# A change to a kernel

A Trainium2 kernel in raw Bass. Each change is traced through the code before it is run; then its result is given, and at the end why.

## The inputs

From the reference program:

~~~python
D_MODEL = 1024
BATCH = 1
SEQ = 512
DEPTH = 1
MEM_LEN = 256
N_HEADS_MLA = 8
QK_NOPE_DIM = 64
QK_ROPE_DIM = 32
QK_HEAD_DIM = QK_NOPE_DIM + QK_ROPE_DIM
V_HEAD_DIM = 64
Q_LORA_RANK = 3 * D_MODEL // 8
KV_LORA_RANK = D_MODEL // 4
MLA_WIDTH = N_HEADS_MLA * V_HEAD_DIM
CONV_WIDTH = D_MODEL // 2
CONV_K = 3
N_HEADS_MEM = 4
MEM_HEAD_DIM = 128
MEM_WIDTH = N_HEADS_MEM * MEM_HEAD_DIM
N_BRANCH = 3
ROPE_BASE = 10000.0
Q_BLOCK = 128
EPS = 1e-6
IN_SIZES = (Q_LORA_RANK, KV_LORA_RANK, QK_ROPE_DIM,
            CONV_WIDTH, CONV_WIDTH, CONV_WIDTH,
            MEM_WIDTH,
            MLA_WIDTH, CONV_WIDTH, MEM_WIDTH,
            N_BRANCH * D_MODEL)
IN_WIDTH = sum(IN_SIZES)
HEAD_DIM = 64
N_FOX_HEADS = 8
N_DIL_HEADS = 8
FOX_WIDTH = N_FOX_HEADS * HEAD_DIM
DIL_WIDTH = N_DIL_HEADS * HEAD_DIM
MIX_WIDTH = FOX_WIDTH + DIL_WIDTH
IN_WIDTH_2 = 3 * FOX_WIDTH + N_FOX_HEADS + 3 * DIL_WIDTH
DILATION_PATTERNS = ((128, 1), (512, 4), (2048, 16))
RMS_EPS = 1e-6
def setup_inputs(seed=0):
    out = dict(first_inputs(seed))
    for name, value in second_inputs(seed + 1).items():
        if name != "x":
            out[name + "_2"] = value
    return out
def setup_inputs(seed=0):
    import zlib
    import numpy as np
    out = dict(_drawn_inputs(seed))
    spreads = {}
    factors = {'q_norm_g': 5.464,
     'kv_norm_g': 4.503,
     'q_head_g': 5.471,
     'k_head_g': 5.435,
     'mem_norm_g': 4.305,
     'mem_q_g': 5.167,
     'mem_k_g': 5.284,
     'conv_b': 3.089,
     'norm1_g_2': 4.041,
     'b_forget_2': 50.408,
     'norm2_g_2': 2.898}
    for name, (base, spread) in spreads.items():
        noise = np.random.default_rng([zlib.crc32(name.encode()), seed]).standard_normal(out[name].shape)
        drawn = base * np.exp(spread * noise) if base else spread * noise
        out[name] = __import__('jax').numpy.asarray(drawn.astype(out[name].dtype))
    for name, factor in factors.items():
        out[name] = (out[name] * factor).astype(out[name].dtype)
    return out
~~~

## The kernel

This version passes the check below. Parts that the changes do not touch are left out, as marked.

~~~python
from contextlib import ExitStack
import numpy as np
import concourse.bass as bass
from concourse import mybir
F32 = mybir.dt.float32
F32R = mybir.dt.float32r
BF16 = mybir.dt.bfloat16
U32 = mybir.dt.uint32
I32 = mybir.dt.int32
ALU = mybir.AluOpType
ACT = mybir.ActivationFunctionType
AX = mybir.AxisListType
P = 128
D = 1024
KD = D // P
T = 512
TB = T // P
MEM = 256
MB = MEM // P
HEADS = 8
QL, KVL = 3, 2
NOPE, ROPE = 64, 32
QKD = NOPE + ROPE
HALF = ROPE // 2
DH = 64
# ... lines 26 to 28 left out
TOPK = 16
NT = 128
DENSE = 3
TD = DENSE * P
# ... lines 33 to 40 left out
NS = 96
NL = NT - NS
ROUNDS = NT // 4
PEER_HEADS = 8
NKEYS = 128
NEG = -1e30
BIG = 3.0e38
# ... lines 48 to 54 left out
CN = {}
# ... lines 56 to 62 left out
LOADS = []
PROJ = []
STEPS = []
# ... lines 66 to 68 left out
def build_schedule():
# ... lines 70 to 74 left out
    def proj(kind, i, loads, temp=False):
# ... lines 76 to 88 left out
    def tile(kind, i, k, m, temp=False):
        return proj(kind, i, [load(kind, i, k * m)], temp)
# ... lines 91 to 94 left out
    def part(n, k0, k1):
        STEPS.append(("part", n, k0, k1))
    def side_by_side(kind):
        n = len(PROJ)
        for k in range(KD - 2):
            part(n, k, k + 1)
            part(n + 1, k, k + 1)
        for i in range(2):
            tile(kind, i, KD, P)
# ... lines 104 to 123 left out
        tile("lat", i, KD, P)
# ... lines 125 to 133 left out
    L = load("uv", 0, KVL * 512)
    for tb in range(TB):
# ... lines 136 to 139 left out
        key = {"qm": "mq", "mk": "mk"}[pairs[n][0]] + str(pairs[n][1]) if n >= 0 else None
# ... lines 141 to 148 left out
        for tb in range(MB):
# ... lines 150 to 255 left out
        post("res", f, [tile("wo", f, KD, P, True)])
# ... lines 257 to 263 left out
    tile("v2", 0, 2, T)
    post("forget", 0, [tile("wf", 0, KD, 8, True)])
    for i in range(1, 8):
        tile("v2", i, 2, T)
# ... lines 268 to 329 left out
    for f in range(KD):
        if f in first_parts:
            STEPS.append(("proj", first_parts[f]))
# ... lines 333 to 352 stand in the diff
def norm_shape(key):
    if key in ("x", "x2", "h2"):
        return KD, D, T
    if key == "mem":
        return KD, D, MEM
# ... lines 358 to 366 left out
def program(nc, t_in, out):
    build_schedule()
    ctx = ExitStack()
    with ctx:
        def sem(name):
            return ctx.enter_context(nc.semaphore(name))
        LOW = 2 * KD * T + NKEEP + NCOLS + NCOLS % 2 + 640 + 24 + 3 * T + 2 + 2 * T
        HH = LOW + 16384
        SB = HH + 12288 + 24 * T
        def place(name, off, shape, dt):
            with nc.sbuf_tensor(name + "_before", [P, off], F32) if off else ExitStack():
                with nc.sbuf_tensor(name, [P] + shape, dt) as buffer:
                    return buffer
        low = place("low", 0, [LOW], F32)
        blocks = place("blocks", LOW, [SB - LOW], F32)
        TAIL = LOW + 16384 + 4096
        staged = place("staged", LOW, [16384], F32)
        tail = place("tail", TAIL, [SB - TAIL], F32)
        def region(off, n, k=None, of=None):
            at, base = of or ((low, 0) if off < LOW else (blocks, LOW))
            v = at[:, off - base:off - base + n]
            return v if k is None else v.rearrange("p (k n) -> p k n", k=k)
        xT = region(0, 4096, KD)
# ... lines 390 to 400 left out
        nmx, rsum, rinv = region(o, 8), region(o + 8, 8), region(o + 16, 8)
# ... lines 402 to 411 left out
        spare_off = o
        o += 2 * T
        assert o == LOW
        NW = 5
# ... lines 416 to 420 left out
        NQ = 3
        sq = region(o, NQ * T, NQ)
        o += NQ * T
        rs = region(o, T)
# ... lines 425 to 439 left out
        sinT = region(o + 2 * T, T)
        qm1 = region(o + 3 * T, 2 * T, 2)
        mv_off = o + 3 * T
# ... lines 443 to 448 stand in the diff
        o += 12 * T
        R1 = o
        lat = region(o, 6 * T, 6)
# ... lines 452 to 459 left out
        memgate = lat[:, 0:4, :]
        cwork = zsm
        zc = region(lists_off + 2 * T, T + 2)
        assert o <= SB, o
# ... lines 464 to 470 stand in the diff
        sk = rt(8192, 2048, 16)
        cand = rt(14336, 1024)
        eq = rt(15360, 1024)
        sc = staged[:, 8192:8192 + 2 * PEER_HEADS * T].rearrange("p (i t) -> p i t", i=2 * PEER_HEADS)
        tva = rt(16384, 1024, 4).rearrange("p t (h k) -> p t h k", h=16)
        tia = rt(17408, 1024, 4).rearrange("p t (h k) -> p t h k", h=16).bitcast(U32)
        tif = rt(18432, 128)
        cs = rt(18560, 64, 4)
# ... lines 479 to 486 left out
        on_chip = staged[:, :].rearrange("p (e t) -> p e t", e=NL)
        VR = UR
        picked = rt(19856, P)
        rated = rt(19984, P)
        token = rt(20112, 4)
        gf = staged[:, 0:D]
        fss = staged[:, D:D + 16]
        fsq = staged[:, 2 * D:2 * D + 8 * T].rearrange("p (u n) -> p u n", u=8)
# ... lines 495 to 501 stand in the diff
        VB = region(R1, TB * T).rearrange("p (t h d) -> p t h d", t=TB, h=HEADS)
        mv = region(mv_off, MB * T, MB)
        PT = region(PT_off, 4 * T, 4)
        PT_odd = region(HH + 6144, 4 * T, 4)
        QB = place("queries_high", q2_off, [4, T], F32R)
        QA = place("queries_stacked", oT_off + 8 * T, [4, T], F32R)
        KA = place("keys_stacked", k2_off, [4, T], F32R)
        KB = place("keys_low", R1 + 4 * T, [4, T], F32R)
        key_bias_parts = place("key_bias_parts", mkT_off, [2, T], F32R)
        hh = place("h_high", HH, [KD, T], F32R)
        hl = place("h_low", 4096, [KD, T], F32R)
# ... lines 513 to 517 left out
        oh = (place("o_high", HH + 4096, [8, T], F32R), place("o_high_mem", PT_off, [4, T], F32R))
# ... lines 519 to 521 left out
        ones = const[:, CN["ones"]:CN["ones"] + P]
# ... lines 523 to 525 left out
        def col(name, i=0, p0=0, p1=P):
            return cols[p0:p1, COLS[name] + i:COLS[name] + i + 1]
        bank = [ctx.enter_context(nc.psum_tensor(f"bank{i}", [P, T], F32)) for i in range(8)]
        pj = [bank[0], bank[1]]
        ax = [bank[2], bank[7]]
# ... lines 531 to 537 left out
        s_x = [sem(f"x_tiles_{c}_loaded") for c in range(4)]
# ... lines 539 to 548 left out
        s_proj = sem("projections_done")
        s_evac = sem("projections_evacuated")
        s_post = sem("post_steps_done")
# ... lines 552 to 564 left out
        s_vb = sem("value_banks_done")
        s_vfree = sem("value_banks_read")
        s_rs = sem("reciprocal_roots_done")
# ... lines 568 to 582 left out
        s_kb = [sem(f"key_bias_in_buffer{i}") for i in range(4)]
        s_slopes = sem("distance_penalties_loaded")
        s_bias_high = sem("key_bias_high_parts")
# ... lines 586 to 591 stand in the diff
        s_rc = sem("scalar_chain")
        s_sk = sem("subkeys_loaded")
        s_cos = sem("angles_ready")
        s_qs = sem("key_scores_done")
        s_qe = sem("key_scores_copied")
        s_half = sem("halves_sorted")
        s_tk = sem("topk_blocks_done")
        s_kept = [sem(f"hidden_kept_slot{i}") for i in range(4)]
# ... lines 600 to 603 left out
        s_el = sem("hidden_elements_gathered")
# ... lines 605 to 611 left out
        s_hx0 = sem("first_channels_transposed")
        s_hx = sem("residual_transposed")
        s_hxc = sem("residual_copied")
# ... lines 615 to 617 left out
        s_hid = sem("hidden_done")
        s_gelu = sem("gelu_done")
# ... lines 620 to 636 left out
        NORMS = [s[1] for s in STEPS if s[0] == "norm"]
        norm_no = {k: i + 1 for i, k in enumerate(NORMS)}
# ... lines 639 to 644 left out
        pi = {(k, i): n for n, (k, i, _) in enumerate(PROJ)}
        evacuated = [not (kind == "v2" and i % 4 < 3) for kind, i, _ in PROJ]
        def ev(n):
            return sum(evacuated[:n + 1])
# ... lines 649 to 672 left out
        for L, (kind, _, _) in enumerate(LOADS):
# ... lines 674 to 676 left out
        post_no = {s[1:3]: s[4] for s in STEPS if s[0] == "post"}
        last_use = {}
        for n, (_, _, loads) in enumerate(PROJ):
# ... lines 680 to 689 left out
        for n, (kind, i, loads) in enumerate(PROJ):
# ... lines 691 to 694 left out
            elif kind in SPLIT:
# ... lines 696 to 699 left out
                if loads[0] >= NW:
                    was, c, _ = LOADS[loads[0] - NW]
# ... lines 702 to 705 left out
        UNITS = sorted(place_after, key=lambda n: (place_after[n], n))
        unit = {n: u for u, n in enumerate(UNITS)}
        split_after = {}
        for u, n in enumerate(UNITS):
            split_after.setdefault(place_after[n], []).append(u)
        assert split_after[-1] == [0, 1, 2]
        def flat(u, part):
            n = UNITS[u]
            if PROJ[n][0] in ("br", "wf"):
# ... lines 715 to 720 stand in the diff
            return KD * 8 if kind == "wf" else KD * QKD if kind == "kpe" else 4 * P if kind == "br" else KD * P
        def row_tile(tb, dh):
            return tb if dh == 0 else (tb + 1) % TB + TB
        ROW_BANKS = (2, 7, 3, 4)
# ... lines 725 to 748 left out
        def at_least(eng, sem, value):
            if not isinstance(value, int) or value > 0:
                eng.wait_ge(sem, value)
        def rounds(eng, n, body, first=False, last=False):
# ... lines 753 to 841 left out
            def tile(e, slot=None):
                slot = e % 4 if slot is None else slot
                keep(e, slot)
                load_u(e + 4, slot)
# ... lines 846 to 1004 left out
        def _(pe):
            mm = nc.tensor.matmul
# ... lines 1007 to 1010 left out
            def proj(n, part=None):
                kind, i, loads = PROJ[n]
                k_begin = begun.get(n, 0)
                k_end = part[1] if part else KD
# ... lines 1015 to 1021 stand in the diff
                    pass
                elif kind in SPLIT:
# ... lines 1024 to 1027 left out
                ps = pj[n % 2]
                w = ring[:, loads[0] % NW, :]
                def run(nk, m, rhs, N=T):
                    for k in range(k_begin, min(k_end, nk)):
                        last = mm(ps[0:m, 0:N], w[:, k * m:(k + 1) * m], rhs(k),
                                  start=(k == 0), stop=(k == nk - 1))
# ... lines 1034 to 1048 stand in the diff
                def values():
                    u = unit[n]
                    c = i % 4
# ... lines 1052 to 1054 left out
                    for tb in range(TB):
                        if i == 4:
                            if tb < TB - 1:
                                pe.wait_ge(s_vfree, tb + 1)
                            else:
                                pe.wait_ge(s_evac, ev(pi[("v2", 3)]))
                        for k in range(2):
                            t = 2 * c + k
                            if i < 4:
                                pe.wait_ge(s_hl, parts0["x2"] + t + 1)
                            for j, (part, x) in enumerate(((0, hh), (0, hl), (1, hh))):
                                last = mm(bank[3 + tb][:, :], x[:, t, tb * P:(tb + 1) * P],
# ... lines 1067 to 1071 left out
                def tok(lhs, nk, chunk):
                    for k in range(nk):
                        L = loads[k // chunk]
                        last = mm(ps[:, :], lhs(k), ring[:, L % NW, (k % chunk) * T:(k % chunk + 1) * T],
# ... lines 1076 to 1079 left out
                if kind == "v2":
                    last = values()
# ... lines 1082 to 1100 left out
            def keep_busy(i, n):
                for _ in range(n):
                    mm(ax[(i + 1) % 2][:, :], ident, const[:, 0:T], start=True, stop=True)
            def sum_squares(key, k):
                nk, width, N = norm_shape(key)
# ... lines 1106 to 1108 left out
                rows = min(width, P)
# ... lines 1110 to 1112 left out
            def rows_transposed(dh, tb, to):
                for k in range(4):
                    last = nc.tensor.transpose(to[:, k * P:(k + 1) * P], xT[:, 4 * dh + k, tb * P:(tb + 1) * P], ident)
                return last
            def norm(key):
                nk = norm_shape(key)[0]
                if key == "mem":
                    i = auxi[("norm", key)]
                    need_aux(i)
                    pe.wait_ge(s_msq, 2 * nk - 1)
                    mm(ax[i % 2][:, 0:MEM], ones, dtmp[:, 0:MEM], start=True, stop=True).then_inc(s_aux, 1)
                    return
                if key in sums:
                    i, j = auxi[("norm", key)], sq0[key] + nk - 1
                    need_aux(i)
                    if key == "x":
                        keep_busy(i, 3)
                    pe.wait_ge(s_sum, sums[key] + nk - 2)
                    mm(ax[i % 2][:, :], ones, rs, start=True, stop=False)
                    if key == "h2":
                        pe.wait_ge(s_post, post_no[("res2", 3)])
                        pe.wait_ge(s_O, O_no[12 + ATT2 - 1])
# ... lines 1135 to 1144 stand in the diff
            def rope():
                i = auxi["rope"]
                need_aux(i)
                pe.wait_ge(s_kpe, 1)
                mm(ax[i % 2][0:QKD, :], rot[0:QKD, 0:QKD], lat[0:QKD, 5, :], start=True, stop=True).then_inc(s_aux, 1)
# ... lines 1150 to 1221 left out
            for s in STEPS:
# ... lines 1223 to 1238 left out
                elif s[0] == "keys":
# ... lines 1240 to 1245 left out
                    pe.wait_ge(s_evac, ev(pi[("wq", i)]))
                    if i >= 4:
                        pe.wait_ge(s_qe, i - 3)
                    else:
                        pe.wait_ge(s_hxc, i + 1)
                    for tb in range(TB):
                        last = mm(bank[3 + i % 4][:, tb * P:(tb + 1) * P], pq[:, i % 4, tb * P:(tb + 1) * P],
                                  sk[:, i, :], start=True, stop=True)
                    last.then_inc(s_qs, 1)
            pe.wait_ge(s_qe, 2 * PEER_HEADS - 2)
            for tb in range(2, TB):
                last = rows_transposed(1, tb, bank[ROW_BANKS[tb]])
            last.then_inc(s_hx, 1)
# ... lines 1259 to 1269 stand in the diff
                pe.wait_ge(s_alo, j + 1)
                for tb in range(DENSE):
                    for wa, wv in ((0, 0), (0, 1), (1, 0)):
                        for dh in range(2):
                            done = mm(bank[2 + 2 * tb + dh][:, :], A2[:, slot, wa, tb * P:(tb + 1) * P],
                                      V2[slot // 2][:, slot % 2, wv, dh * T:(dh + 1) * T],
# ... lines 1276 to 1297 left out
        def _(act):
            chain = [0]
            table = [None]
            def A(out, in_, function, **parameters):
                if function in (ACT.Ln, ACT.Exp):
                    ln_exp_table()
                elif function not in (ACT.Square, ACT.Identity, ACT.Copy):
                    table[0] = function
                return nc.scalar.activation(out, in_, function, **parameters)
# ... lines 1307 to 1310 left out
            def link(ins):
                chain[0] += 1
                ins.then_inc(s_rc, 1)
                act.wait_ge(s_rc, chain[0])
            def cast():
              act.wait_ge(s_raw, 16)
              act.wait_ge(s_const, 16)
              for dst, name, n in ((msf, "msf", 128), (msd, "msd", 512)):
                c = CN[name] - NKEEP
                nc.scalar.copy(dst, craw[:, c:c + n]).then_inc(s_cast, 1)
              act.wait_ge(s_ct, 1)
              nc.scalar.copy(cnt, ob[:, :]).then_inc(s_cast, 1)
# ... lines 1323 to 1328 stand in the diff
                        for tb in range(TB):
                            if tb < TB - 1:
                                act.wait_ge(s_vb, (TB - 1) * (i // 4) + tb + 1)
                            else:
                                act.wait_ge(s_proj, n + 1)
                            nc.scalar.copy(V[:, tb], bank[3 + tb][:, :].rearrange("p (h d) -> p h d", h=HEADS))\
                                .then_inc(s_vfree if tb < TB - 1 else s_evac, 1)
                    return
                act.wait_ge(s_proj, n + 1)
                ps = pj[n % 2]
# ... lines 1339 to 1395 left out
            def high_weights(u):
                kind, _, loads = PROJ[UNITS[u]]
                n = unit_size(u)
                L = loads[0]
# ... lines 1400 to 1412 left out
            def squares(key, parts=None):
                nk, width, N = norm_shape(key)
                rows = min(width, P)
                for k in parts or range(nk):
# ... lines 1417 to 1444 left out
                    A(sq[0:rows, j % NQ, 0:N], src, ACT.Square, scale=width ** -0.5).then_inc(s_sq, 1)
            def norm(key):
                nk, width, N = norm_shape(key)
                rows = min(width, P)
                if ("sq", key) not in STEPS and key not in ("x2", "h2", "mem"):
                    squares(key)
                if key == "x":
                    high_weights(0)
                    high_weights(1)
                elif key == "h2":
                    high_weights(waiting.pop(0))
                i, j = auxi[("norm", key)], norm_no[key]
                ln_exp_table()
# ... lines 1458 to 1470 stand in the diff
                act.wait_ge(s_cos, 2)
                A(cosT[NOPE:QKD, :], cosT[NOPE:QKD, :], ACT.Sin).then_inc(s_tab, 1)
            def E(a, qb):
# ... lines 1474 to 1479 left out
                N, c = (qb + 1) * P if a >= 12 else n_keys(a) * P, 4 * (a % 2) + qb
# ... lines 1481 to 1483 left out
                else:
                    A(probabilities(a, qb)[:, 0:N], scores[:, 0:N], ACT.Exp, bias=nmx[:, c:c + 1]).then_inc(s_E, 1)
# ... lines 1486 to 1501 left out
            for s in STEPS:
# ... lines 1503 to 1533 left out
                elif s[0] == "key_biases":
                    act.wait_ge(s_post, post_no[("forget", 0)])
                    nc.scalar.copy(key_bias_parts[0:8, 0, :], zsm[0:8, 2, :]).then_inc(s_bias_high, 1)
                    act.wait_ge(s_slopes, 16)
                    nc.scalar.copy(key_bias_parts[32:40, 0, :], zsm[32:40, 2, :]).then_inc(s_bias_high, 1)
                elif s[0] == "split":
                    for k in range(s[2], s[3]):
                        if s[1] == "b":
                            act.wait_ge(s_post, post_no[(("gate", "conv", "mgate")[k // 4], k % 4)])
                            if k == 0:
                                act.wait_ge(s_zero, 16 * NKEYS // 4)
                            nc.scalar.copy(oh[k // 8][:, k % 8, :], oT[:, k, :]).then_inc(s_hh, 1)
                            continue
                        if s[1] == "y":
                            act.wait_ge(s_post, post_no[("rb", 3 * k + 2)])
                            act.wait_ge(s_proj, last_x + 1)
                        else:
# ... lines 1551 to 1556 stand in the diff
                            act.wait_ge(s_hk, (KD - 1) * H_NO[s[1]] + k + 1)
# ... lines 1558 to 1566 stand in the diff
                    i = s[1]
# ... lines 1568 to 1586 stand in the diff
            high_u(1, 1)
            act.wait_ge(s_proj, len(PROJ))
            high_u(2, 2)
            act.wait_ge(s_hx, 1)
            for tb in range(TB):
                nc.scalar.copy(xT[:, row_tile(tb, 1), :], bank[ROW_BANKS[tb]][:, :]).then_inc(s_hxc, 1)
# ... lines 1593 to 1648 left out
        def _(dve):
            V = nc.vector
            chain = [0]
            def link(ins):
                chain[0] += 1
                ins.then_inc(s_d, 1)
                dve.wait_ge(s_d, chain[0])
            ended = {}
            def end(ins, s, name):
                ended[name] = (s, ended.pop(name, (s, 0))[1] + 1)
                ins.then_inc(s, 1)
            def settle():
                if ended:
                    dve.wait_ge(*list(ended.values())[-1])
            dve.wait_ge(s_par, 16)
# ... lines 1664 to 1676 stand in the diff
                        dst, src, g = hT[:, k, :], xT[:, k, :], col({"x2": "norm1", "h2": "norm2"}[key], k)
                    elif key == "ql":
                        dst = src = lat[:, k, :]
                        g = col("qn", k)
                    elif key == "kvl":
                        dst = src = lat[:, QL + k, :]
                        g = col("kvn", k)
# ... lines 1684 to 1698 left out
                    else:
                        k_ = km1[:, int(key[1:]) % 2, :]
                        V.tensor_tensor(k_[NOPE:QKD, :], lat[NOPE:QKD, 5, :], rs[NOPE:QKD, :], ALU.mult)
                        dst = src = k_[0:NOPE, :]
                        g, r = col("kh", 0, 0, NOPE), rs[0:NOPE, :]
                    ins = V.scalar_tensor_tensor(dst, src, g, r, ALU.mult, ALU.mult)
                    if key in H_NO and k < KD - 1:
                        ins.then_inc(s_hk, 1)
                    if key in H_NO and k == KD - 1:
                        end(ins, s_norm, "s_norm")
# ... lines 1709 to 1715 stand in the diff
                src, low, high = {"b": (oT, ol, oh[k // 8][:, k % 8, :]), "y": (yT, yl, hh[:, k % 8, :]),
                                  "o": (oT, ol, hh[:, k % 8, :])}[key]
                dve.wait_ge(s_hh, parts0[key] + k + 1)
                V.tensor_tensor(low[:, k, :], src[:, k, :], high.bitcast(F32), ALU.subtract).then_inc(s_hl, 1)
            def low_h(phase, k):
                dve.wait_ge(s_hh, parts0[phase] + k + 1)
                V.tensor_tensor(hl[:, k, :], hT[:, k, :], hh[:, k, :].bitcast(F32), ALU.subtract).then_inc(s_hl, 1)
            def add_squares(key, k):
# ... lines 1724 to 1728 left out
                V.tensor_tensor(rs, so_far, sq[:, j % NQ, :], ALU.add).then_inc(s_sum, 1)
# ... lines 1730 to 1812 left out
            def post(kind, i, ns):
# ... lines 1814 to 1828 left out
                    end(V.tensor_tensor(oT[:, 4 + i, :], w[:, 0, :], g, ALU.mult), s_post, "s_post")
                elif kind == "gate":
                    dve.wait_ge(s_O, O_no[HEADS - 1])
                    end(V.tensor_tensor(oT[:, i, :], oT[:, i, :], e[0], ALU.mult), s_post, "s_post")
# ... lines 1833 to 1835 left out
                    end(V.tensor_tensor(oT[:, 8 + i, :], oT[:, 8 + i, :], memgate[:, i, :], ALU.mult), s_post, "s_post")
                elif kind == "rb":
# ... lines 1838 to 1841 left out
                        end(V.tensor_tensor(yT[:, f, :], r, e[0], ALU.mult), s_post, "s_post")
                    else:
                        link(V.tensor_tensor(dtmp, r, e[0], ALU.mult))
                        end(V.tensor_tensor(yT[:, f, :], yT[:, f, :], dtmp, ALU.add), s_post, "s_post")
                    dve.wait_ge(s_post, post_no[("rb", i)])
                elif kind in ("res", "res2"):
                    end(V.tensor_tensor(xT[:, i, :], xT[:, i, :], e[0], ALU.add), s_post, "s_post")
                else:
# ... lines 1850 to 1853 left out
                    V.scalar_tensor_tensor(z1, z, 0.0, z0, ALU.min, ALU.subtract).then_inc(s_fmag, 1)
                    dve.wait_ge(s_fch, 1)
                    link(V.scalar_tensor_tensor(z0, z, 0.0, z1, ALU.min, ALU.subtract))
                    link(V.tensor_scalar(z0, z0, -1.0, None, ALU.mult))
                    link(V.memset(z1, 1.0))
                    end(V.tensor_tensor_scan(z2, z1, z0, 0.0, ALU.mult, ALU.add), s_post, "s_post")
# ... lines 1860 to 1867 stand in the diff
                elif s[0] == "angles":
                    angles()
                elif s[0] == "rope":
# ... lines 1871 to 1883 left out
                elif s[0] == "key_biases":
                    for i, r in enumerate((slice(0, 8), slice(32, 40))):
                        dve.wait_ge(s_bias_high, i + 1)
                        V.tensor_tensor(key_bias_parts[r, 1, :], zsm[r, 2, :], key_bias_parts[r, 0, :].bitcast(F32),
                                        ALU.subtract).then_inc(s_bias_low, 1)
                elif s[0] == "qk_low":
                    qk_low(s[1])
            def low_u(e, slot):
                dve.wait_ge(s_uhi, e + 1)
# ... lines 1893 to 1898 stand in the diff
                for tb in range(TB):
                    ins = V.max(tva[:, tb, i, 0:8], b[:, tb, :])
                link(ins)
                for tb in range(TB):
                    ins = V.max_index(tia[:, tb, i, 0:8], tva[:, tb, i, 0:8], b[:, tb, :])
                link(ins)
                for tb in range(TB):
                    ins = V.match_replace(b[:, tb, :], tva[:, tb, i, 0:8], b[:, tb, :], -BIG)
                link(ins)
                yield
                for tb in range(TB):
                    ins = V.max(tva[:, tb, i, 8:16], b[:, tb, :])
                link(ins)
                for tb in range(TB):
                    ins = V.max_index(tia[:, tb, i, 8:16], tva[:, tb, i, 8:16], b[:, tb, :])
                link(ins)
            def retrieve(h):
# ... lines 1916 to 1925 left out
                for tb in range(TB):
                    ins = V.max(cs[:, tb, 0:8], ch[:, tb, :])
                link(ins)
                yield
                for tb in range(TB):
                    ins = V.max_index(ci[:, tb, 0:8], cs[:, tb, 0:8], ch[:, tb, :])
# ... lines 1932 to 1961 left out
                ks = slice(TOPK * h, TOPK * (h + 1))
                link(V.scalar_tensor_tensor(number, sel[:, 0, :], float(NKEYS), sel[:, 1, :], ALU.mult, ALU.add))
                for tb in range(TB):
                    part = slice(TOPK * tb, TOPK * (tb + 1))
                    ins = V.tensor_scalar(place[:, part], number[:, part], float(TD if tb < DENSE else P),
# ... lines 1967 to 1990 left out
            for tb in range(1, DENSE):
                ins = V.tensor_scalar(token[:, tb:tb + 1], token[:, 0:1], float(P * tb), None, ALU.add)
            link(ins)
            lows = 0
            for h in range(PEER_HEADS):
# ... lines 1996 to 2002 stand in the diff
                if h == 0:
# ... lines 2004 to 2018 stand in the diff
                dve.wait_ge(s_vhi, j + 1)
                V.tensor_tensor(V2[slot // 2][:, slot % 2, 1], VR[:, slot, :], V2[slot // 2][:, slot % 2, 0].bitcast(F32),
                                ALU.subtract).then_inc(s_vlo, 1)
                dve.wait_ge(s_ahi, j + 1)
                V.tensor_tensor(A2[:, slot, 1], AF[:, slot, 0:TD], A2[:, slot, 0].bitcast(F32), ALU.subtract)\
                    .then_inc(s_alo, 1)
            def rate(g):
                dve.wait_ge(s_el, g * 64 + 64)
# ... lines 2027 to 2074 left out
def _tiles(np_, w, cols_per_tile):
    K, F = w.shape
    t = w.reshape(K // 128, 128, F // cols_per_tile, cols_per_tile).transpose(2, 1, 0, 3)
    return np_.ascontiguousarray(t).reshape(F // cols_per_tile, 128, -1)
def _rows(np_, w, per):
    K, F = w.shape
# ... lines 2081 to 2108 left out
def kernel(**inputs):
# ... lines 2110 to 2116 left out
    part = {k: w[:, at[i]:at[i + 1]] for i, k in enumerate(
        ("ql", "kvl", "kpe", "cb", "cc", "cu", "qm", "ga", "gc", "gm", "r"))}
# ... lines 2119 to 2123 left out
    br = _np.stack([tl(a[k][0]) for k in ("w_br_attn", "w_br_conv", "w_br_mem")], axis=1).reshape(24, 128, -1)
    r = tl(part["r"]).reshape(3, 8, 128, -1).transpose(1, 0, 2, 3).reshape(24, 128, -1)
    w2 = a["w_in_2"][0]
    fq, fk, fv, wf, dq, dk, dv = (w2[:, i:j] for i, j in ((0, 512), (512, 1024), (1024, 1536), (1536, 1544),
                                                          (1544, 2056), (2056, 2568), (2568, 3080)))
    qk2 = _np.concatenate([_np.stack([tl(q), tl(k)], axis=1).reshape(8, 128, -1) for q, k in ((fq, fk), (dq, dk))])
    invf = (_np.float32(10000.0) ** (-_np.arange(0, 32, 2, dtype=_np.float32) / _np.float32(32))).astype(_np.float32)
    col = lambda k: _cols(_np, a[k][0])
# ... lines 2132 to 2160 left out
    for name, x in arrays.items():
        x = _np.ascontiguousarray(x)
        feed[f"in_{name}"] = x
        t_in[name] = nc.dram_tensor(f"in_{name}", x.shape, _mybir.dt.from_np(x.dtype), kind="ExternalInput").ap()
    out = nc.dram_tensor("out_0", (512, 1024), _mybir.dt.float32, kind="ExternalOutput").ap()
    program(nc, t_in, out)
    res = _run(nc, [feed], core_ids=[0])
    return res.results[0]["out_0"].reshape(1, 512, 1024)
~~~

## The check

Each version is built for the chip and then run in the instruction-level simulator with its race detector on. The run must end, and the outputs must be finite and agree with the reference within bounds. A version can fail by a data race, a semaphore race, a deadlock, NaN or inf, wrong values, a read of memory that it has not written, or a refusal by the build. The simulator fills memory that was never written with NaN and refuses most reads of bytes that still belong to an earlier tile.

## Change 1, to the kernel above

~~~diff
--- before.py
+++ after.py
@@ -333,20 +333,21 @@
             post("res2", f, [first_parts[f]])
         else:
             post("res2", f, [tile("wo2", f, KD, P, True)])
+        STEPS.append(("early_high", "h2", f))
+        STEPS.append(("early_low", "h2", f))
         STEPS.append(("square", "h2", f))
         if 0 < f < KD - 1:
             STEPS.append(("sum", "h2", f))
+    part(len(PROJ), 0, 4)
     STEPS.append(("norm", "h2"))
-    STEPS.append(("high_h", "h2"))
-    side_by_side("wq")
-    part(len(PROJ), 0, 4)
+    STEPS.append(("first_channels",))
+    tile("wq", 0, KD, P)
+    part(len(PROJ), 0, 2)
     STEPS.append(("keys", 0))
-    for i in range(2, 2 * PEER_HEADS):
-        if i > 2:
-            tile("wq", i, KD, P)
-        STEPS.append(("keys", i - 1))
-        if i == 2:
-            tile("wq", i, KD, P)
+    for i in range(1, 2 * PEER_HEADS):
+        tile("wq", i, KD, P)
+        if i > 1:
+            STEPS.append(("keys", i - 1))
     STEPS.append(("keys", 2 * PEER_HEADS - 1))
 SPLIT = ("lat", "kpe", "conv", "gate", "qm", "r", "br", "wo", "wf", "v2", "qk2", "wo2", "wq")
 PHASES = (("x", KD), ("b", 12), ("y", KD), ("x2", KD), ("o", KD), ("h2", KD))
@@ -443,6 +444,7 @@
         o += 5 * T
         assert o <= HH
         o = HH + 12288
+        root_rows = region(spare_off, T)
         oT = region(o, 12 * T, 12)
         oT_off = o
         memT = region(o + 8 * T, KD * MEM, KD)
@@ -464,7 +466,7 @@
         yT = region(R1, 4096, KD)
         def rt(off, n, k=None):
             return region(TAIL + off, n, k, (tail, TAIL))
-        UR = rt(0, 4 * 1024, 4)
+        UR = region(HH, 4 * 1024, 4)
         AF = rt(12288, 4 * T, 4)
         pq = AF
         GR = rt(14336, 4 * TD, 4)
@@ -495,7 +497,7 @@
         U4 = place("u_tiles_split", TAIL + 4096, [4, 2, KD, P], F32R)
         U2 = place("u_split", TAIL + 4096, [2, 2, KD, P], F32R)
         U2_third = place("u_split_third", TAIL + 10240, [2, KD, P], F32R)
-        V2 = [place("v_split0", TAIL + 4096, [2, 2, D], F32R), place("v_split1", HH, [2, 2, D], F32R)]
+        V2 = [place("v_split0", TAIL + 4096, [2, 2, D], F32R), place("v_split1", HH + 4096, [2, 2, D], F32R)]
         A2 = place("a_split", TAIL + 16384, [4, 2, TD], F32R)
         rows_in = region(4096, 4 * D, 4)
         VA = region(HH + 4096, TB * T).rearrange("p (t h d) -> p t h d", t=TB, h=HEADS)
@@ -586,6 +588,12 @@
         s_bias_low = sem("key_bias_low_parts")
         s_qk = sem("query_and_key_low_parts")
         s_twice = [[sem(f"second_query_copies{u}"), sem(f"second_key_copies{u}")] for u in range(2)]
+        s_early_high = sem("early_high_parts")
+        s_early_low = sem("early_low_parts")
+        s_scaled = sem("projections_scaled")
+        s_tok = sem("token_sums_done")
+        s_tokrs = sem("token_roots_done")
+        s_hs = sem("hidden_scaled")
         s_fmag = sem("forget_magnitudes_ready")
         s_fch = sem("forget_logs_done")
         s_d = sem("vector_chain")
@@ -715,6 +723,25 @@
                 return B2[slots[n]][:, part]
             return (U2_third[:, part] if slots[n] == 2 else U2[:, slots[n], part]).rearrange("p k e -> p (k e)")
         H_NO = {"x": 0, "x2": 1, "h2": 2}
+        EARLY_PHASES = ("h2", )
+        def early_high(key, k):
+            return oh[0][:, k, :]
+        def early_low(key, k):
+            return hl[:, k, :] if key == "h2" else (KA if key == "x" else QA)[:, k, :] if k < 4 else \
+                (oh[1] if key == "x" else KA)[:, k - 4, :]
+        def early_no(key, k):
+            return KD * EARLY_PHASES.index(key) + k + 1
+        scaled_no = {}
+        for s in STEPS:
+            if s[0] == "scaled":
+                scaled_no[s[1]] = len(scaled_no) + 1
+        def wait_evacuated(eng, n):
+            if n in scaled_no:
+                eng.wait_ge(s_scaled, scaled_no[n])
+            else:
+                eng.wait_ge(s_evac, ev(n))
+        def roots(key):
+            return root_rows if key in ("h2",) else rs
         parts0 = {key: sum(n for _, n in PHASES[:i]) for i, (key, _) in enumerate(PHASES)}
         def unit_size(u):
             kind = PROJ[UNITS[u]][0]
@@ -1015,7 +1042,7 @@
                 if part:
                     begun[n] = k_end
                 if n >= 2 and k_begin == 0:
-                    pe.wait_ge(s_evac, ev(n - 2))
+                    wait_evacuated(pe, n - 2)
                     if PROJ[n - 2][0] == "qk2":
                         pe.wait_ge(s_qk, PROJ[n - 2][1] + 1)
                 if k_begin:
@@ -1034,15 +1061,21 @@
                     return last
                 def split(m, nk=KD):
                     u = unit[n]
-                    phase = {"lat": "x", "br": "b", "wo": "y", "wf": "x2", "wo2": "o", "wq": "h2"}.get(kind)
+                    phase = {"lat": "x", "br": "b", "wo": "y", "wf": "x2", "wo2": "o"}.get(kind)
                     first = i < 3 if kind == "br" else i == 0
+                    early = {"wq": "h2"}.get(kind)
                     x_low = {"br": ol, "wo": yl, "wo2": ol}.get(kind, hl)
                     for k in range(k_begin, min(k_end, nk)):
                         t = 4 * (i % 3) + k if kind == "br" else k
                         if first and phase is not None:
                             pe.wait_ge(s_hl, parts0[phase] + t + 1)
                         high = oh[t // 8][:, t % 8, :] if kind == "br" else hh[:, t, :]
-                        for j, (part, x) in enumerate(((0, high), (0, x_low[:, t, :]), (1, high))):
+                        low = x_low[:, t, :]
+                        if early:
+                            high, low = early_high(early, t), early_low(early, t)
+                            if kind == "wq" and i == 0:
+                                pe.wait_ge(s_early_low, early_no("h2", t))
+                        for j, (part, x) in enumerate(((0, high), (0, low), (1, high))):
                             last = mm(ps[0:m, :], flat(u, part)[:, k * m:(k + 1) * m], x,
                                       start=(k == 0 and j == 0), stop=(k == nk - 1 and j == 2))
                     return last
@@ -1135,10 +1168,17 @@
                         rows_transposed(0, 0, bank[3]).then_inc(s_hx0, 1)
                     pe.wait_ge(s_sq, j + 1)
                     mm(ax[i % 2][:, :], ones, sq[:, j % NQ, :], start=False, stop=True).then_inc(s_aux, 1)
+                    if key in ("h2", ):
+                        for tb in range(TB):
+                            to, tokens = ax[(i + 1) % 2][:, 2 * tb:2 * tb + 2], slice(tb * P, (tb + 1) * P)
+                            mm(to, rs[:, tokens], ones[:, 0:2], start=True, stop=False)
+                            last = mm(to, sq[:, j % NQ, tokens], ones[:, 0:2], start=False, stop=True)
+                        last.then_inc(s_tok, 1)
                     if key == "h2":
                         for tb in range(1, TB):
                             rows_transposed(0, tb, bank[3 + tb]).then_inc(s_hx0, 1)
-                    keep_busy(i, 3)
+                    if key not in EARLY_PHASES:
+                        keep_busy(i, 3)
                     return
                 for k in range(nk):
                     sum_squares(key, k)
@@ -1259,11 +1299,11 @@
             pe.wait_ge(s_evac, ev(len(PROJ) - 1))
             def hidden(e, slot):
                 pe.wait_ge(s_ulo, e + 1)
-                at_least(pe, s_gelu, e - 1)
+                at_least(pe, s_hs, e - 1)
                 for k in range(KD):
-                    for w, x in ((0, hh), (0, hl), (1, hh)):
-                        last = mm(bank[slot % 2][:, :], U4[:, slot, w, k, :], x[:, k, :],
-                                  start=(k == 0 and x is hh and w == 0), stop=(k == KD - 1 and w == 1))
+                    for j, (w, x) in enumerate(((0, early_high), (0, early_low), (1, early_high))):
+                        last = mm(bank[slot % 2][:, :], U4[:, slot, w, k, :], x("h2", k),
+                                  start=(k == 0 and j == 0), stop=(k == KD - 1 and j == 2))
                 last.then_inc(s_hid, 1)
             def outputs(j, slot, first=False):
                 pe.wait_ge(s_vlo, j + 1)
@@ -1323,6 +1363,8 @@
               nc.scalar.copy(idb, ident).then_inc(s_cast, 1)
             def evac(n):
                 kind, i, _ = PROJ[n]
+                if n in scaled_no:
+                    return
                 if kind == "v2":
                     if i % 4 == 3:
                         V = (VA, VB)[i // 4]
@@ -1458,13 +1500,19 @@
                 act.wait_ge(s_aux, i + 1)
                 if j > 1:
                     act.wait_ge(s_norm, j - 1)
-                r = rs[0:rows, 0:N]
+                r = roots(key)[0:rows, 0:N]
                 if key == "x":
                     act.wait_ge(s_par, 16)
                 A(r, ax[i % 2][0:rows, 0:N], ACT.Ln, bias=col("eps", 0, 0, rows),
                   scale=1.0 / width if key == "mem" else 1.0).then_inc(s_auxfree[i % 2], 1)
                 act.wait_ge(s_auxfree[i % 2], i // 2 + 1)
                 A(r, r, ACT.Exp, scale=-0.5).then_inc(s_rs, 1)
+                if key in ("h2", ):
+                    n = EARLY_PHASES.index(key) - EARLY_PHASES.index("h2")
+                    act.wait_ge(s_tok, n + 1)
+                    A(rinv[:, 0:2 * TB], ax[(i + 1) % 2][:, 0:2 * TB], ACT.Ln, bias=col("eps")).then_inc(s_tokrs, 1)
+                    act.wait_ge(s_tokrs, 2 * n + 1)
+                    A(rinv[:, 0:2 * TB], rinv[:, 0:2 * TB], ACT.Exp, scale=-0.5).then_inc(s_tokrs, 1)
             def rope_tables():
                 act.wait_ge(s_cos, 1)
                 A(sinT[NOPE:QKD, :], rtmp[NOPE:QKD, :], ACT.Sin).then_inc(s_tab, 1)
@@ -1551,6 +1599,11 @@
                             act.wait_ge(s_O, O_no[12 + 2 * k + 1])
                             act.wait_ge(s_proj, pi[("qk2", ATT2 - 1)] + 1)
                         nc.scalar.copy(hh[:, k, :], (yT if s[1] == "y" else oT)[:, k, :]).then_inc(s_hh, 1)
+                elif s[0] == "first_channels":
+                    for k in range(TB):
+                        act.wait_ge(s_hx0, TB)
+                        act.wait_ge(s_early_low, early_no("h2", KD - 1))
+                        nc.scalar.copy(xT[:, k, :], bank[3 + k][:, :]).then_inc(s_hxc, 1)
                 elif s[0] == "high_h":
                     for k in range(KD):
                         if k < KD - 1:
@@ -1558,9 +1611,6 @@
                         else:
                             act.wait_ge(s_norm, norm_no[s[1]])
                         nc.scalar.copy(hh[:, k, :], hT[:, k, :]).then_inc(s_hh, 1)
-                        if s[1] == "h2" and k >= TB:
-                            act.wait_ge(s_hx0, TB)
-                            nc.scalar.copy(xT[:, k - TB, :], bank[3 + k - TB][:, :]).then_inc(s_hxc, 1)
                     if s[1] == "x":
                         high_weights(2)
                 elif s[0] == "keys":
@@ -1568,19 +1618,22 @@
                     if i in EXP_KEYS:
                         rank_exponentials(EXP_KEYS.index(i))
                     act.wait_ge(s_qs, i + 1)
-                    nc.scalar.copy(sc[:, i, :], bank[3 + i % 4][:, :]).then_inc(s_qe, 1)
+                    for tb in range(TB):
+                        tokens = slice(tb * P, (tb + 1) * P)
+                        ins = A(sc[:, i, tokens], bank[3 + i % 4][:, tokens], ACT.Identity,
+                                scale=rinv[:, 2 * tb:2 * tb + 1])
+                    ins.then_inc(s_qe, 1)
             def high_u(e, slot):
                 act.wait_ge(s_u[slot], (e - slot) * 4 + 16)
                 at_least(act, s_hid, e - 3)
                 nc.scalar.copy(U4[:, slot, 0].rearrange("p k e -> p (k e)"), UR[:, slot, :]).then_inc(s_uhi, 1)
             def kept_tile(e, slot):
-                act.wait_ge(s_hid, e + 1)
-                at_least(act, s_kept[slot], (e - slot) * 8)
-                A(AF[:, slot, :], bank[slot % 2][:, :], ACT.Gelu).then_inc(s_gelu, 1)
+                act.wait_ge(s_hs, e + 1)
+                A(AF[:, slot, :], AF[:, slot, :], ACT.Gelu).then_inc(s_gelu, 1)
                 high_u(e + 3, (slot + 3) % 4)
             def on_chip_tile(e):
-                act.wait_ge(s_hid, e + 1)
-                A(on_chip[:, e - NS, :], bank[e % 2][:, :], ACT.Gelu).then_inc(s_gelu, 1)
+                act.wait_ge(s_hs, e + 1)
+                A(on_chip[:, e - NS, :], on_chip[:, e - NS, :], ACT.Gelu).then_inc(s_gelu, 1)
                 if e + 3 < NT:
                     high_u(e + 3, (e + 3) % 4)
             high_u(0, 0)
@@ -1664,13 +1717,45 @@
             dve.wait_ge(s_const, 16)
             link(V.tensor_scalar(col("qh", 0, 0, QKD), col("qh", 0, 0, QKD), QKD ** -0.5, None, ALU.mult))
             link(V.tensor_scalar(col("mq"), col("mq"), P ** -0.5, None, ALU.mult))
-            def norm(key):
+            def early_parts(key, k, low):
+                x, g = xT[:, k, :], col({"x": "norm", "x2": "norm1", "h2": "norm2"}[key], k)
+                if not low:
+                    if key == "x":
+                        dve.wait_ge(s_x[k // 2], 16)
+                    else:
+                        dve.wait_ge(s_post, post_no[({"x2": "res", "h2": "res2"}[key], k)])
+                    V.tensor_scalar(early_high(key, k), x, g, None, ALU.mult).then_inc(s_early_high, 1)
+                    return
+                dve.wait_ge(s_early_high, early_no(key, k))
+                V.scalar_tensor_tensor(early_low(key, k), x, g, early_high(key, k).bitcast(F32),
+                                       ALU.mult, ALU.subtract).then_inc(s_early_low, 1)
+            def scaled(n):
+                kind, i, _ = PROJ[n]
+                dve.wait_ge(s_rs, norm_no["x"])
+                dve.wait_ge(s_proj, n + 1)
+                ps = pj[n % 2]
+                if kind == "lat":
+                    V.tensor_tensor(lat[:, i, :], ps[:, :], roots("x"), ALU.mult).then_inc(s_scaled, 1)
+                    return
+                link(V.tensor_tensor(lat[0:QKD, 5, :], ps[0:QKD, :], roots("x")[0:QKD, :], ALU.mult))
+                V.tensor_tensor(lat[0:ROPE, 5, :], ps[NOPE:QKD, :], roots("x")[NOPE:QKD, :], ALU.mult)\
+                    .then_inc(s_scaled, 1)
+            def scaled_values():
+                dve.wait_ge(s_tokrs, 2)
+                for tb in range(TB):
+                    if tb < TB - 1:
+                        dve.wait_ge(s_vb, tb + 1)
+                    else:
+                        dve.wait_ge(s_proj, pi[("v2", 3)] + 1)
+                    V.tensor_scalar(VA[:, tb].rearrange("p h d -> p (h d)"), bank[3 + tb][:, :],
+                                    rinv[:, 2 * tb:2 * tb + 1], None, ALU.mult).then_inc(s_vfree, 1)
+            def norm(key, ks=None):
                 nk, width, N = norm_shape(key)
                 rows = min(width, P)
                 j = norm_no[key]
                 dve.wait_ge(s_rs, j)
-                r = rs[0:rows, 0:N]
-                for k in range(nk):
+                r = roots(key)[0:rows, 0:N]
+                for k in ks or range(nk):
                     if key == "x":
                         dst, src, g = hT[:, k, :], xT[:, k, :], col("norm", k)
                     elif key in ("x2", "h2"):
@@ -1709,7 +1794,8 @@
                     if key in H_NO and k > 0:
                         low_h(key, k - 1)
                 if key in H_NO:
-                    low_h(key, KD - 1)
+                    if k == KD - 1:
+                        low_h(key, KD - 1)
                 else:
                     end(ins, s_norm, "s_norm")
             def low_part(key, k):
@@ -1860,8 +1946,18 @@
             for s in STEPS:
                 if s[0] in ("norm", "rope", "O", "post"):
                     settle()
-                if s[0] == "norm":
+                if s[0] == "norm" and s[1] in ("h2", ):
+                    pass
+                elif s[0] == "norm":
                     norm(s[1])
+                elif s[0] == "normalise":
+                    norm(s[1], range(s[2], s[3]))
+                elif s[0] in ("early_high", "early_low"):
+                    early_parts(s[1], s[2], s[0] == "early_low")
+                elif s[0] == "scaled":
+                    scaled(s[1])
+                elif s[0] == "scaled_values":
+                    scaled_values()
                 elif s[0] == "split":
                     for k in range(s[2], s[3]):
                         low_part(s[1], k)
@@ -1893,6 +1989,17 @@
                 V.tensor_tensor(U4[:, slot, 1].rearrange("p k e -> p (k e)"), UR[:, slot, :],
                                 U4[:, slot, 0].rearrange("p k e -> p (k e)").bitcast(F32),
                                 ALU.subtract).then_inc(s_ulo, 1)
+            def scale_hidden(e, slot):
+                dve.wait_ge(s_hid, e + 1)
+                at_least(dve, s_kept[slot], (e - slot) * 8)
+                V.tensor_tensor(AF[:, slot, :], bank[slot % 2][:, :], roots("h2"), ALU.mult).then_inc(s_hs, 1)
+            def scale_hidden_on_chip(e):
+                dve.wait_ge(s_hid, e + 1)
+                V.tensor_tensor(on_chip[:, e - NS, :], bank[e % 2][:, :], roots("h2"), ALU.mult).then_inc(s_hs, 1)
+            def next_low_u(e):
+                if e >= 3:
+                    scale_hidden(e - 3, (e - 3) % 4)
+                low_u(e, e % 4)
             def sorted_half(i):
                 dve.wait_ge(s_qe, i + 1)
                 b = sc[:, i, :].rearrange("p (t k) -> p t k", t=TB)
@@ -1996,7 +2103,7 @@
                 for i, _ in enumerate(retrieve(h)):
                     query_lows(h, i)
                     for _ in range(0 if h < EARLY else FIRST_LOWS_AT[i] if h == EARLY else LOWS_AT[i]):
-                        low_u(lows, lows % 4)
+                        next_low_u(lows)
                         lows += 1
                     if h > 1 and i == 3:
                         set_gates(h - 1)
@@ -2004,15 +2111,23 @@
                     set_gates(0)
                 query_lows(h, 8)
             for _ in range(4):
-                low_u(lows, lows % 4)
+                next_low_u(lows)
                 lows += 1
             set_gates(PEER_HEADS - 1)
             while lows % 4:
-                low_u(lows, lows % 4)
+                next_low_u(lows)
                 lows += 1
-            with dve.Fori(lows // 4, NT // 4) as it:
+            with dve.Fori(lows // 4, NS // 4) as it:
                 for u in range(4):
+                    scale_hidden(it * 4 + (u - 3), (u + 1) % 4)
                     low_u(it * 4 + u, u)
+            for e in range(NS - 3, NT):
+                if e < NS:
+                    scale_hidden(e, e % 4)
+                else:
+                    scale_hidden_on_chip(e)
+                if e + 3 < NT:
+                    low_u(e + 3, (e + 3) % 4)
             def gated(j, it, slot, hid):
                 dve.wait_ge(s_g[slot], it * 16 + 16)
                 V.tensor_tensor(AF[:, slot, 0:TD], hid, GR[:, slot, :], ALU.mult).then_inc(s_act, 1)
~~~

### Trace

1. Hunks in diff order.
- Schedule: per f it adds `early_high`, `early_low`. `part(len(PROJ),0,4)` comes before the h2 norm, then `first_channels`. `high_h` and `side_by_side("wq")` go.
- `root_rows` at `spare_off`. `UR` moves to HH. `V2[1]` moves to HH+4096.
- Six semaphores and helper functions are added.
- PE: `wait_evacuated`, `split` with early operands, four token sums into `ax[(i+1)%2][:, 0:8]`, `hidden` on `s_hs`.
- ACT: roots go to `root_rows`, token roots to `rinv`, first channels are copied, key scores are scaled, Gelu runs in place.
- DVE: `early_parts`, the h2 norm is skipped, `scale_hidden*`, `next_low_u`, new loop bounds.

2. Memory. `TAIL = LOW + 16384 + 4096` equals HH+4096. The old UR was HH+4096..8192 and the new UR is HH..HH+4096, where `hh` lies. `oh[0]` is HH+4096..8192, 8*512 words, so it is disjoint from the new UR. U4 starts at TAIL+4096 = HH+8192, clear of both. `V2[1]` takes 2*2*1024 = 4096 words over `oh[0]`, as it formerly lay over `hh`. Each time it covers the operand of `hidden`, so the need that hidden work end first is the same. VR follows UR into HH, and V2[1] is now outside it. UR and the operands have exchanged places consistently.

3. Does a U load overwrite `hh` while `wo2` still reads it? The first `load_u` waits are left out. Nothing printed shows a load issued that early, so no fault can be established here.

4. Is `oh[0]` free when h2 channel 0 is written? VA (HH+4096..6144) and PT_odd (HH+6144..8192) lie there. DVE waits for post ("res2",0), whose wo2 projection contracts all eight o channels. Each o channel was split after its `s_O` wait, so the attention matmuls have ended. The write is ordered. The low part goes to `hl` at 4096, last read by the qk2/v2 projections, which precede attention. wo2 reads `ol`, whose address is not printed; `low_part("o")` takes its source from `oT` at HH+12288.

5. Early operands. k=0: high gets x*g and raises `s_early_high` to 1. DVE waits for 1, then computes (x*g)-high and raises `s_early_low` to 1. k=7 gives 8 and 8. PE wq0 waits for t+1 at t=0..3 before the norm step and t=4..7 after it. wq1 and `hidden` follow on the same PE queue. Could PE hang in the first part? The early steps need only res2 posts, which precede that part, and the ACT `high_weights` pop in the norm precedes its `s_aux` wait. No cycle is visible.

6. Token sums. lhsT is `rs[:, tokens]` (K=128 channels, M=128 tokens), rhs is `ones[:, 0:2]`. Output columns are 0:2, 2:4, 4:6, 6:8. Each group closes before the next `start=True`. By the Trainium skill's PSUM page that start clears bits over the bank but not data, so the finished columns survive. `rs` is no longer overwritten by ACT, because `roots("h2")` is `root_rows`. The bank differs from the one ACT reads after `s_aux`. `keep_busy` for h2, which wrote the same bank, is dropped.

7. Token roots. ACT waits `s_tok` 1, Ln writes eight columns and sets `s_tokrs` to 1, ACT waits for it, and Exp sets 2. The key copy uses `rinv[:, 2*tb]` as scale with no wait for 2; is that a stale scalar? It sits behind `s_qs`; PE raised that after waiting `ev(wq,i)`, which comes from an ACT evacuation issued after Exp. The Trainium skill's ScalarE queue is strict FIFO, and that evacuation's completion lies between the write and the read. This closes the question.

8. Banks 2 and 7 later take transposes for ROW_BANKS, and bank 2 or 7 now has an extra ACT reader. The transposes for tb 0 and 1 are in left-out lines. `ev(wq,0)` from ACT follows the Ln read, so any placement after a key wait is ordered.

9. `first_channels`: `s_hx0` reaches 1+3 = 4 = TB. ACT also waits `s_early_low` 8, so neither PE transposes nor DVE still read xT 0..3. The four `s_hxc` increments then serve keys 0..3 (`i + 1`). The removed high_h supplied the same four.

10. Arithmetic. Queries are linear in h, so x*g scores times the token root equal the old scores; partitions of the score block are tokens. Hidden has tokens on the free axis, and `root_rows` is produced by the all-ones matmul across all 128 partitions. Gelu runs after the multiplication. Squares already carry width**-0.5, so Ln with scale 1 is right in both places.

11. Projection order: wq0, part of wq1, keys0, wq1, wq2, keys1, wq3, keys2. wq4 evacuates to `pq[0]` after ACT has handled keys 0, which waited `s_qs` 1. No live query is lost.

12. Hidden start. DVE does low 0,1,2. At e=3 it calls `scale_hidden(0)`, waiting `s_hid` 1. `s_hs` 1 frees ACT Gelu 0 and then `high_u(3)`, which allows low 3. PE hidden 0 and 1 need no scaling, and hidden 2 waits `s_hs` 1, so bank 0 has been read. No cycle is visible here.

13. Could a later head's exponential sit behind a kept tile that now needs DVE? ACT formerly waited only `s_hid`. Low e already needed high e, hence hidden e-3, but ACT now trails DVE's scaling. ACT's interleaving in lines 1593 to 1648 and `LOWS_AT` are left out, so this stays a risk and not a finding.

14. Loop. The loop's expressions, with it=10 put in as a sample number: u=0 scales 37 in slot 1 with kept wait (37-1)*8 = 288, then low 40; u=3 scales 40 in slot 0 with wait 320. Last trip it=23 scales 89..92 and lows 92..95. The tail e=93 scales 93 and lows 96. e=96 goes to on-chip row 0. e=124 lows 127, and e=127 scales row 31. All 128 tiles are covered once.

15. AF protection: the `s_kept` wait moved with the first write to DVE, and ACT's in-place Gelu follows `s_hs` e+1. `pq` shares AF, but all key matmuls precede hidden on PE, and DVE waits `s_hid`. Each scaling has one PSUM input and an SBUF output, legal for VectorE. `root_rows` visibility reaches DVE through `s_uhi`, issued by ACT after the root Exp.

16. `root_rows` occupies the first T words at `spare_off`, and other users of that space are left out. A left-out wait on the vanished h2 `s_norm` or `s_hk` counts would hang; none is printed.

17. Weighing: no printed line fails. The riskiest new access is DVE reading banks 0/1 that PE reuses, closed by `at_least(pe, s_hs, e - 1)`. The remaining doubt is ACT/DVE interleaving and the unseen load waits, so deadlock or a race would be next in rank. The forecast is a pass.

Verdict before the run: it passes the check (chance of passing: 75 in 100).

### Result

The version passed the check. It also gave the right result on a Trainium2 chip.

## Why change 1 passed

A near version deadlocked:

~~~text
DeadlockException: Deadlock detected!
simulate(): machine quiescent with 55 timeline(s) still parked — deadlock:
  core 0 I-11268: parked on SemWait { wait: SyncWait { sync_type: semaphore, id: 181, ant_name: Some("hidden_scaled"), wait_mode: sem_ge_imm, wait_value: Some(1), wait_reg: None }, receive_overhead_ns: 8 }
  core 0 I-13852: parked on SemWait { wait: SyncWait { sync_type: semaphore, id: 236, ant_name: Some("u_high_parts"), wait_mode: sem_ge_imm, wait_value: Some(4), wait_reg: None }, receive_overhead_ns: 7 }
[cut]
~~~

From that version to this one (the hunks that bear on the fault; 4 others are left out):

~~~diff
--- before.py
+++ after.py
@@ -1998,6 +1998,6 @@
                 V.tensor_tensor(on_chip[:, e - NS, :], bank[e % 2][:, :], roots("h2"), ALU.mult).then_inc(s_hs, 1)
             def next_low_u(e):
-                if e >= 4:
-                    scale_hidden(e - 4, e % 4)
+                if e >= 3:
+                    scale_hidden(e - 3, (e - 3) % 4)
                 low_u(e, e % 4)
             def sorted_half(i):
@@ -2118,12 +2118,15 @@
                 next_low_u(lows)
                 lows += 1
-            with dve.Fori(lows // 4, NS // 4 + 1) as it:
+            with dve.Fori(lows // 4, NS // 4) as it:
                 for u in range(4):
-                    scale_hidden(it * 4 + (u - 4), u)
+                    scale_hidden(it * 4 + (u - 3), (u + 1) % 4)
                     low_u(it * 4 + u, u)
-            for e in range(NS, NT):
-                scale_hidden_on_chip(e)
-                if e + 4 < NT:
-                    low_u(e + 4, e % 4)
+            for e in range(NS - 3, NT):
+                if e < NS:
+                    scale_hidden(e, e % 4)
+                else:
+                    scale_hidden_on_chip(e)
+                if e + 3 < NT:
+                    low_u(e + 3, (e + 3) % 4)
             def gated(j, it, slot, hid):
                 dve.wait_ge(s_g[slot], it * 16 + 16)
~~~

The tightest place is the new ring between DVE and ACT. `kept_tile(0)` now waits `s_hs` 1 before its Gelu and only then issues `high_u(3)`, which takes `s_uhi` to 4. `low_u(3)` on DVE waits `s_uhi` 4. So DVE must scale tile 0 before it blocks in `low_u(3)`. The line `scale_hidden(e - 3, (e - 3) % 4)` under `if e >= 3` does that. It needs only `s_hid` 1, for which `low_u(0)` suffices on the DVE side.

The near version had `if e >= 4` and `scale_hidden(e - 4, e % 4)`, so the scaling of tile 0 stood behind `low_u(3)` in program order. Its message fits. I-13852 waits `u_high_parts` for 4, which is `low_u(3)`. I-11268 waits `hidden_scaled` for 1. Likely that is ACT's `kept_tile(0)`, although PE's `hidden(2)` waits for the same value.

The loop and tail keep the lag of three: the last loop trip scales 89 to 92 and makes lows 92 to 95, and the tail starts at `NS - 3` = 93. The deciding rule comes from the code: an engine that waits cannot reach its own later increment. The message confirms it. The version ran correctly in the simulator and, as a separate result, on the chip.

The trace in hindsight. The forecast was right. Step 12 decided it: it places `scale_hidden(0)` ahead of low 3 and follows `s_hs` 1 to Gelu 0 and `high_u(3)`. Step 14 carries the lag to the end; its 288, 320, 89..92 and row 31 recount correctly.

Step 13 is false in "ACT formerly waited only `s_hid`": the removed lines of `kept_tile` also held `at_least(act, s_kept[slot], (e - slot) * 8)`, a real wait from e = 4 on. Step 15 has that wait right. Step 4 says without support that the qk2 projections "precede attention": the printed "o" split waits `s_proj` for `pi[("qk2", ATT2 - 1)] + 1` as well as `s_O`, and this wait, ahead of wo2, already shows the reads of `hl` ended before the early low parts are written.

Steps 3, 8, 13 and 16 left doubts on left-out lines, and step 7 took the evacuation of wq by ACT from such lines. The pass shows no deadlock from ACT's interleaving or `LOWS_AT`, and no race found from early U loads or `spare_off`. Step 17 named the bank reuse as the riskiest place, though the near version broke in step 12's ring.

To carry over. When a stage moves from one engine to another inside a software pipeline, write out the first trips of both queues and check that the new increment stands before the first wait that depends on it, here `scale_hidden(0)` before `low_u(3)`.
